# A change to a kernel

A Trainium2 kernel in raw Bass. Each change is traced through the code before it is run; then its result is given, and at the end why.

## The inputs

From the reference program:

~~~python
D_MODEL = 1024
BATCH = 1
SEQ = 256
DEPTH = 2
N_HEADS_MLA = 8
MLA_QK_NOPE = 64
MLA_QK_ROPE = 32
MLA_V = 64
MLA_Q_RANK = 768
MLA_KV_RANK = 256
MLA_QK = MLA_QK_NOPE + MLA_QK_ROPE
N_HEADS_SB = 8
SB_HEAD = 64
N_HEADS_MOBA = 8
MOBA_HEAD = 64
MOBA_BLOCK = 256
MOBA_TOPK = 3
MOBA_Q_CHUNK = 32
Q_BLOCK = 128
ROPE_THETA = 500000.0
PARTIAL_ROPE_DIM = MOBA_HEAD // 4
D_FF = 4 * D_MODEL
N_BRANCH = 3
EPS = 1e-6
NEG_INF = -1e30
W_MLA = N_HEADS_MLA * MLA_V
W_SB = N_HEADS_SB * SB_HEAD
W_MOBA = N_HEADS_MOBA * MOBA_HEAD
IN_SPLITS = (MLA_Q_RANK, MLA_KV_RANK, MLA_QK_ROPE, 3 * W_SB, 3 * W_MOBA, N_BRANCH * D_MODEL)
D_IN = sum(IN_SPLITS)
SPLIT_POINTS = [int(v) for v in np.cumsum(IN_SPLITS)[:-1]]
GRID_W = 64
CTX_LEN = 256
D_MIX = D_MODEL
W_F = D_MIX // 4
W_ATT = D_MIX // 4
W_CONV = D_MIX // 4
W_POOL = D_MIX // 4
HEAD_DIM = 64
N_HEADS = W_ATT // HEAD_DIM
N_KV_HEADS = N_HEADS // 2
GQA = N_HEADS // N_KV_HEADS
KV_DIM = N_KV_HEADS * HEAD_DIM
F_HEADS = 4
def setup_inputs(seed=0):
    out = dict(first_inputs(seed))
    for name, value in second_inputs(seed + 1).items():
        if name != "x":
            out[name + "_2"] = value
    return out
def setup_inputs(seed=0):
    import zlib
    import numpy as np
    out = dict(_drawn_inputs(seed))
    spreads = {}
    factors = {'norm1_g': 4.847,
     'q_norm_g': 8.0,
     'kv_norm_g': 8.0,
     'final_norm_g': 2.745,
     'ctx_2': 6.793,
     'b_mod_2': 2.819,
     'q_gain_2': 28.794,
     'k_gain_2': 29.594,
     'conv_b_2': 43.37,
     'pool_scale_2': 4.818}
    for name, (base, spread) in spreads.items():
        noise = np.random.default_rng([zlib.crc32(name.encode()), seed]).standard_normal(out[name].shape)
        drawn = base * np.exp(spread * noise) if base else spread * noise
        out[name] = __import__('jax').numpy.asarray(drawn.astype(out[name].dtype))
    for name, factor in factors.items():
        out[name] = (out[name] * factor).astype(out[name].dtype)
    return out
~~~

## The kernel

This version passes the check below. Parts that the changes do not touch are left out, as marked.

~~~python
from contextlib import ExitStack
import numpy as np
import concourse.bass as bass
from concourse import mybir
F32 = mybir.dt.float32
F32R = mybir.dt.float32r
BF16 = mybir.dt.bfloat16
I32 = mybir.dt.int32
ACT = mybir.ActivationFunctionType
ALU = mybir.AluOpType
AX_X = mybir.AxisListType.X
P = 128
D = 1024
KT = D // P
S = 256
TT = S // P
DEPTH = 2
HD = 64
# ... lines 19 to 22 left out
CW = 256
RAW = 5
SPLIT = 2
SLOT = KT * CW
# ... lines 27 to 31 left out
QK = 96
# ... lines 33 to 35 left out
MBQ, MBK, MBV, UQ, UKV = 11, 13, 15, 17, 21
GB, WSB, GC, WMB, GA, WMLA, WOUT, FF = 22, 26, 28, 32, 34, 38, 40, 44
FF_ORDER = [("up", 0), ("up", 1), ("down", 0), ("up", 2), ("down", 1), ("up", 3), ("down", 2), ("down", 3)]
FF_STEPS = [(kind, q, c) for kind, q in FF_ORDER for c in range(4)]
N_CHUNKS = FF + len(FF_STEPS)
PAIR_STEP = [6, 8, 10, 12, 17, 19, 21, 23, 25, 27, 29, 31]
PAIR_LAG = 2
SB, MB, MLA = range(3)
# ... lines 44 to 59 left out
def units_of(j):
    if is_down(j):
        return 0
    if j == UKV:
        return 6
    return 2 if is_out(j) else 1
RING = [sum(units_of(i) for i in range(j)) for j in range(N_CHUNKS + 1)]
DONE = [sum(max(1, units_of(i)) for i in range(j)) for j in range(N_CHUNKS + 1)]
# ... lines 68 to 98 left out
class Links:
    def __init__(self, engine, sem):
        self.engine, self.sem, self.n = engine, sem, 0
    def __call__(self, instruction):
        self.n += 1
        instruction.then_inc(self.sem, 1)
        self.engine.wait_ge(self.sem, self.n)
class Memory:
# ... lines 107 to 112 left out
    def sem(self, name):
        s = self.stack.enter_context(self.nc.semaphore(f"{self.tag}_{name}"))
        self.sems.append(s)
        return s
# ... lines 117 to 122 left out
def start_program(nc, a, keep):
    with ExitStack() as stack:
# ... lines 125 to 133 left out
        half = m.sb("half", [P, 2, S])
# ... lines 135 to 137 left out
        const_in, x_in, c_in, pos_in = (m.sem(n) for n in ("const_in", "x_in", "c_in", "pos_in"))
        pos_ready, pos_spread, turned, x_copied, c_turned = (
            m.sem(n) for n in ("pos_ready", "pos_spread", "turned", "x_copied", "c_turned"))
        c_expd, ang_ready, sin_ready, bf_ready, dve_link = (
            m.sem(n) for n in ("c_expd", "ang_ready", "sin_ready", "bf_ready", "dve_link"))
# ... lines 143 to 145 left out
        with nc.Block() as block:
            @block.sync
            def _(sp):
                sp.dma_start(k[:], a["consts1"]).then_inc(const_in, 16)
                sp.dma_start(x_tok[:], a["x"].rearrange("b (t p) d -> p (b t) d", p=P)).then_inc(x_in, 16)
                for v, src in enumerate((a["c"][0], a["c_2"][0], a["c_ctx_2"])):
                    sp.dma_start(c_rows[v * KT:(v + 1) * KT, :], src.rearrange("(k p) -> k p", p=P)).then_inc(c_in, 16)
                sp.dma_start(pos_i[:], a["positions"]).then_inc(pos_in, 16)
# ... lines 154 to 170 left out
            def _(act):
                act.wait_ge(const_in, 16)
                act.activation(keep.ident_bf[:], k[:, K_IDENT:K_IDENT + P], ACT.Copy).then_inc(bf_ready, 1)
                act.activation(keep.neg_bf[:], k[:, K_NEG:K_NEG + P], ACT.Copy).then_inc(bf_ready, 1)
                act.wait_ge(c_turned, 1)
                act.activation(c_exp[:], c_ps[:, 0:3 * KT], ACT.Exp, scale=-1.0).then_inc(c_expd, 1)
                for i in range(4):
                    act.wait_ge(turned, i + 1)
                    act.activation(keep.x[:, 2 * i:2 * i + 2, :], banks[i][:].rearrange("p (k t) -> p k t", k=2),
                                   ACT.Copy).then_inc(x_copied, 1)
                act.wait_ge(ang_ready, 1)
                act.activation(turn[:], ang[:], ACT.Sin).then_inc(sin_ready, 1)
                act.activation(half[:], ang[:], ACT.Sin, scale=0.5).then_inc(sin_ready, 1)
# ... lines 184 to 211 left out
def first_layers(nc, a, keep):
    with ExitStack() as stack:
        m = Memory(nc, stack, "first")
        raw = [m.sb(f"raw{i}", [P, SLOT]) for i in range(RAW)]
        w_hi = [m.sb(f"w_hi{i}", [P, SLOT], F32R) for i in range(SPLIT)]
        w_lo = [m.sb(f"w_lo{i}", [P, SLOT], F32R) for i in range(SPLIT)]
        h_hi = m.sb("h_hi", [P, KT, S], F32R)
        h_lo = m.sb("h_lo", [P, KT, S], F32R)
        parts = m.sb("parts", [P, 32, S], F32R)
        lat_hi, lat_lo = parts[:, 0:8, :], parts[:, 8:16, :]
        o_hi = {SB: parts[:, 16:20, :], MB: parts[:, 24:28, :], MLA: parts[:, 0:4, :]}
        o_lo = {SB: parts[:, 20:24, :], MB: parts[:, 28:32, :], MLA: parts[:, 4:8, :]}
        ff_hi = [parts[:, 0:8, :], parts[:, 16:24, :]]
        ff_lo = [parts[:, 8:16, :], parts[:, 24:32, :]]
# ... lines 226 to 241 left out
        mb_v = m.sb("mb_v", [P, TT, 512])
# ... lines 243 to 255 left out
        sums = m.sb("sums", [P, SUM_SLOTS, CW])
# ... lines 257 to 265 left out
        acc = [s_bank[0], s_bank[1], t_bank[0], o_bank]
        ssq = misc[:, 0:S]
        mod_ps = misc[:, S:S + 48]
        cols_ps = misc[:, S + 64:S + 64 + N_ROWS]
# ... lines 270 to 276 stand in the diff
        sq_ready, ssq_done, rstd_guess, ssq_used, full_ready, h_hi_made, h_ready = (
            m.sem(n) for n in ("sq_ready", "ssq_done", "rstd_guess", "ssq_used", "full_ready", "h_hi_made", "h_ready"))
        lat_scaled, lat_hi_made, lat_ready = (m.sem(n) for n in ("lat_scaled", "lat_hi_made", "lat_ready"))
        rope_swapped, rope_cos, rope_done, kpe_spread = (
            m.sem(n) for n in ("rope_swapped", "rope_cos", "rope_done", "kpe_spread"))
        scores_done, second_done, values_done = (m.sem(n) for n in ("scores_done", "second_done", "values_done"))
        z_ready, max_ready, exp_ready, prob_ready = (
            m.sem(n) for n in ("z_ready", "max_ready", "exp_ready", "prob_ready"))
        arg_ready, arg_exp, prob_t_ready, o_hi_made, o_ready = (
            m.sem(n) for n in ("arg_ready", "arg_exp", "prob_t_ready", "o_hi_made", "o_ready"))
        gate_ready, merge_added, merged_hi, merged_ready = (
            m.sem(n) for n in ("gate_ready", "merge_added", "merged_hi", "merged_ready"))
        relu_ready, relu_sqd, ff_hi_made, ff_ready = (
            m.sem(n) for n in ("relu_ready", "relu_sqd", "ff_hi_made", "ff_ready"))
        act_link, dve_link, pool_link = m.sem("act_link"), m.sem("dve_link"), m.sem("pool_link")
# ... lines 292 to 300 left out
        for j in range(N_CHUNKS):
            stream += [item for item in SUM_ORDER if SUM_STEP.get(item) == j - 2]
            stream.append(("chunk", j))
        place = {item: n for n, item in enumerate(stream)}
        def shape_of(j):
            if j == KPE:
                return KT, QK
            if UQ <= j < UKV:
                return Q_RANK // P, 2 * QK
            if j == UKV:
                return KV_RANK // P, 1024
            if is_out(j):
                return 4, 512
            return KT, CW
        def source_of(j):
            if j < QL:
                return "w_in", 0, C_SB + j * CW
            if j < KPE:
                return "w_in", 0, C_QL + (j - QL) * CW
            if j == KPE:
                return "w_in", 0, C_KPE - HD
            if j < UQ:
                return "w_in", 0, C_MB + (j - MBQ) * CW
            if j < UKV:
                return "w_uq", 0, (j - UQ) * 2 * QK
            if j == UKV:
                return "w_ukv", 0, 0
            for name, first, gates in (("w_o_sb", WSB, 1), ("w_o_moba", WMB, 2), ("w_o_mla", WMLA, 0)):
                if first - 4 <= j < first:
                    return "w_in", 0, C_GATE + gates * D + (j - first + 4) * CW
                if first <= j < first + 2:
                    return name, 0, (j - first) * 512
            if j < FF:
                return "w_out", 0, (j - WOUT) * CW
            kind, q, c = FF_STEPS[j - FF]
            return ("w_ff1", 0, q * D + c * CW) if kind == "up" else ("w_ff2", q * D, c * CW)
# ... lines 337 to 342 stand in the diff
        by_dve = [n % 3 != 1 if n < ADA_FIRST else v == 1 for n, (item, v) in enumerate(SUMS)]
        summed_no = [sum(by_dve[i] == by_dve[n] for i in range(n + 1)) for n in range(len(SUMS))]
        last_sum = {item: n for n, (item, v) in enumerate(SUMS)}
        def wait_summed(engine, n):
            engine.wait_ge(summed_dve if by_dve[n] else summed_pool, summed_no[n])
        def columns_before(j):
            return sum(item not in SUM_STEP or min(SUM_STEP[item] + SUM_LAG[v], N_CHUNKS - 1) <= j for item, v in SUMS)
        def sum_rows(engine, link, n):
# ... lines 351 to 354 left out
            w = raw[place[item] % RAW][:].rearrange("p (k c) -> p k c", k=KT)
# ... lines 356 to 364 left out
            else:
                if item[0] == "mod2":
                    wait_summed(engine, n - 1)
                link(engine.tensor_tensor(w, w, c.rearrange("p (k a) -> p k a", a=1).broadcast_to([P, KT, CW]),
                                          ALU.mult))
                for half in (4, 2):
# ... lines 371 to 375 left out
        def pair_stage(j):
            return [(n, s) for s in (2, 1, 0) for n, at in enumerate(PAIR_STEP) if at + s * PAIR_LAG == j]
        def qkv(branch):
            return {SB: (sb_q, sb_k, sb_v), MB: (mb_q, mb_k, mb_v), MLA: (mla_q, mla_k, mla_v)}[branch]
# ... lines 380 to 383 left out
        for j in range(UQ, UKV):
            ropes[j] = (mla_q[64:96, 2 * (j - UQ):2 * (j - UQ) + 2, :], 64, 96, "mla", SWAP_MLA)
        rope_no = {j: n for n, j in enumerate(sorted(ropes))}
# ... lines 387 to 390 left out
        with nc.Fori(0, DEPTH) as layer:
            with nc.Block() as block:
                @block.sync
                def _(sp):
                    one = bass.ds(layer, 1)
                    for name, at, n in (("b_ada", R_ADA, 48), ("norm1_g", R_N1, 8), ("norm2_g", R_N2, 8),
                                        ("q_norm_g", R_QN, 6), ("kv_norm_g", R_KVN, 2), ("b_mod_2", R_MOD2, N_MOD2)):
                        sp.dma_start(rows[at:at + n, :], a[name][one].rearrange("a (k p) -> (a k) p", p=P)).then_inc(
                            rows_in, 16)
                    for n, (kind, i) in enumerate(stream):
# ... lines 401 to 407 stand in the diff
                            src = a["w_ada" if kind == "ada" else "w_mod_2"][one, :, i * CW:(i + 1) * CW]
                            dst = raw[n % RAW][:].rearrange("p (k c) -> p k c", k=KT)
                        else:
                            name, r0, c0 = source_of(i)
                            nk, ncol = shape_of(i)
                            src = a[name][one, r0:r0 + nk * P, c0:c0 + ncol]
                            dst = view(raw[n % RAW], i)
# ... lines 415 to 428 stand in the diff
                        wait_summed(pe, n)
                        if kind == "ada":
                            pe.wait_ge(ssq_used, 1 + sum(j >= at for at in LAT_STEP))
# ... lines 432 to 458 left out
                    def scores(n):
                        branch, pair = n // 4, n % 4
                        q, kk, _ = qkv(branch)
                        if pair == 0:
# ... lines 463 to 466 left out
                            if branch == MLA:
                                for e in range(6):
                                    wait_evacuated(pe, RING[UKV] + e)
                                pe.wait_ge(rope_done, rope_no[UKV - 1] + 1)
                                pe.wait_ge(kpe_spread, 1)
                        for i in range(2):
# ... lines 473 to 482 left out
                            else:
                                pe.matmul(s[:, 0:P], qh[:, 0:P], kh[:, 0:P], start=True, stop=False,
                                          skip_group_check=True)
                                pe.matmul(s[:, 0:P], keep.ident_bf[:], keep.neg_bf[:], start=False, stop=True,
                                          skip_group_check=True)
                                pe.matmul(s[:, P:P + S], qh[:, P:S], kh, start=True, stop=False,
                                          skip_group_check=True)
# ... lines 490 to 492 left out
                    def second_products(n):
                        for i in range(2):
# ... lines 495 to 498 left out
                            if n // 4 == SB:
                                pe.matmul(t[:, 0:S], tri, prob[i][:, 0:S], start=True, stop=False,
                                          skip_group_check=True)
                                pe.matmul(t[:, P:S], ones, prob[i][:, S:S + P], start=False, stop=True,
                                          skip_group_check=True)
                                last = pe.matmul(t[:, S:S + P], tri, prob[i][:, S:S + P], start=True, stop=True,
                                                 skip_group_check=True)
# ... lines 506 to 509 left out
                    def values(n):
                        branch, pair = n // 4, n % 4
                        v = qkv(branch)[2]
                        if n:
                            pe.wait_ge(o_ready, n)
                        for i in range(2):
# ... lines 516 to 518 left out
                            pe.matmul(out[:, 0:S], v[:, 0, h * HD:(h + 1) * HD], prob_t[i][:, 0:S], start=True,
                                      stop=False, skip_group_check=True)
                            last = pe.matmul(out[:, P:S], v[:, 1, h * HD:(h + 1) * HD], prob_t[i][:, S:S + P],
                                             start=False, stop=True, skip_group_check=True)
                        last.then_inc(values_done, 1)
                    def bank_of(u):
# ... lines 525 to 580 stand in the diff
                            if j in (0, FF):
# ... lines 582 to 588 stand in the diff
                    for n in range(ADA_FIRST):
                        columns(n, 0)
                    for j in range(N_CHUNKS):
                        if j == FF:
# ... lines 593 to 598 left out
                            latent_squares(NORM_KV)
                        for n in range(columns_before(j - 1), columns_before(j)):
                            columns(n, j)
                        chunk(j)
# ... lines 603 to 615 stand in the diff
                                wait_evacuated(act, RING[WOUT + t // 2])
                            act.activation(sq[:, t:t + 2, :], keep.x[:, t:t + 2, :], ACT.Square).then_inc(sq_ready, 1)
                    def rstd_start(norm, dim):
                        act.wait_ge(ssq_done, norm + 1)
                        link(act.activation(rstd[:], ssq, ACT.Ln, bias=eps_col, scale=1.0 / dim))
                        act.activation(rstd[:], rstd[:], ACT.Exp, scale=-0.5).then_inc(rstd_guess, 1)
                    def h_high(n):
                        for t in range(KT):
                            act.wait_ge(full_ready, 8 * n + t + 1)
                            act.activation(h_hi[:, t, :], full[:, t, :], ACT.Copy).then_inc(h_hi_made, 1)
                    def latent_high(norm):
                        lo, hi = (0, 6) if norm == NORM_Q else (6, 8)
                        act.wait_ge(lat_scaled, norm - NORM_Q + 1)
                        for t in range(lo, hi):
                            act.activation(lat_hi[:, t, :], lat[:, t, :], ACT.Copy,
                                           scale=cols[:, R_QN + t:R_QN + t + 1]).then_inc(lat_hi_made, 1)
                    def after_scores(n):
                        if n // 4 == SB:
                            for i in range(2):
                                act.wait_ge(scores_done, 2 * n + i + 1)
                                act.activation(z_copy[i], s_bank[i][:, 0:384], ACT.Copy)
# ... lines 637 to 648 left out
                    def after_second(n):
                        for i in range(2):
# ... lines 651 to 653 left out
                            else:
                                act.wait_ge(second_done, 2 * n + i + 1)
                                act.activation(prob_t[i][:], t_bank[i][:, 0:384], ACT.Copy).then_inc(prob_t_ready, 1)
                    def after_values(n):
                        act.wait_ge(values_done, n + 1)
                        act.activation(o_hi[n // 4][:, n % 4, :], o_bank[:, 0:S], ACT.Copy).then_inc(o_hi_made, 1)
                    def evacuate(j):
                        if is_out(j) or WOUT <= j < FF or is_down(j):
                            return
                        for e in range(units_of(j)):
                            u = RING[j] + e
                            act.wait_ge(unit_done, DONE[j] + e + 1)
                            done, bank = evacuated[u % 2], dense[u % 2]
                            two = bank[:].rearrange("p (m t) -> p m t", m=2)
# ... lines 668 to 671 left out
                            elif j in (SBV, SBV + 1, MBV, MBV + 1):
                                v, c = (sb_v, j - SBV) if j < QL else (mb_v, j - MBV)
                                act.activation(v[:, :, c * CW:(c + 1) * CW], two, ACT.Copy).then_inc(done, 1)
                            elif j == KPE:
                                act.activation(kpe[64:96, :], bank[64:96, 0:S], ACT.Copy).then_inc(done, 1)
                            elif j < KPE:
                                t = 2 * (j - QL)
                                act.activation(lat[:, t:t + 2, :], two, ACT.Copy)
                                act.activation(sq[:, t:t + 2, :], two, ACT.Square).then_inc(done, 1)
                            elif j < MBV:
                                act.activation(ropes[j][0], two, ACT.Copy,
                                               scale=HEAD_SCALE if j < MBK else 1.0).then_inc(done, 1)
                            elif j < UKV:
                                act.activation(mla_q[0:QK, 2 * (j - UQ):2 * (j - UQ) + 2, :], two[0:QK], ACT.Copy,
                                               scale=MLA_SCALE).then_inc(done, 1)
                            elif j == UKV and e < 4:
                                act.activation(mla_k[0:HD, 2 * e:2 * e + 2, :], two[0:HD], ACT.Copy).then_inc(done, 1)
                            elif j == UKV:
                                act.activation(mla_v[:, e - 4, :], bank[:], ACT.Copy).then_inc(done, 1)
                            elif j < WOUT:
# ... lines 692 to 694 left out
                                act.activation(gate[:, t:t + 2, :], two, ACT.Exp, scale=-1.0).then_inc(done, 1)
                            else:
# ... lines 697 to 699 left out
                                act.activation(relu[n % 2], two, ACT.Relu).then_inc(done, 1)
                                wait_evacuated(act, u)
                                if c == 0 and q >= 2:
                                    act.wait_ge(unit_done, DONE[DOWN_END[q - 2]])
                                act.activation(ff_hi[q % 2][:, 2 * c:2 * c + 2, :], relu[n % 2],
                                               ACT.Square).then_inc(ff_hi_made, 1)
                    squares(NORM1)
# ... lines 707 to 714 stand in the diff
                            squares(NORM2)
                            rstd_start(NORM2, D)
                            h_high(1)
                        for n, stage in pair_stage(j):
                            (after_scores, after_second, after_values)[stage](n)
                        if j in LAT_STEP:
# ... lines 721 to 729 stand in the diff
                                act.wait_ge(merge_added, 4 + 2 * (j - WMLA) + e + 1)
                                act.activation(h_hi[:, t:t + 2, :], merged[:, t:t + 2, :], ACT.Copy).then_inc(
                                    merged_hi, 1)
                @block.gpsimd
                def _(pool):
# ... lines 735 to 738 left out
                    for j in range(N_CHUNKS):
# ... lines 740 to 762 left out
                            pool.tensor_tensor(relu_sq[n % 2], relu[n % 2], relu[n % 2], ALU.mult).then_inc(relu_sqd, 1)
                        for n, (item, _) in enumerate(SUMS):
                            if SUM_STEP.get(item) == j and not by_dve[n]:
                                sum_rows(pool, link, n)
# ... lines 767 to 778 stand in the diff
                        dve.wait_ge(columns_done, made)
                        dve.wait_ge(cols_ready, 1)
                        dve.tensor_tensor(mod[:, lo:hi], mod_ps[:, lo:hi], cols[:, R_ADA + lo:R_ADA + hi],
                                          ALU.add).then_inc(mod_read, 1)
# ... lines 783 to 816 left out
                    def h_low(n):
                        for t in range(KT):
                            dve.wait_ge(full_ready, 8 * n + t + 1)
                            dve.wait_ge(h_hi_made, 8 * n + t + 1)
                            dve.tensor_tensor(h_lo[:, t, :], full[:, t, :], h_hi[:, t, :].bitcast(F32),
                                              ALU.subtract).then_inc(h_ready, 1)
                    def latent_low(norm):
# ... lines 824 to 828 left out
                        for t in range(lo, hi):
                            dve.wait_ge(lat_hi_made, t + 1)
                            dve.scalar_tensor_tensor(out=lat_lo[:, t, :], in0=lat[:, t, :],
                                                     scalar=cols[:, R_QN + t:R_QN + t + 1],
                                                     in1=lat_hi[:, t, :].bitcast(F32), op0=ALU.mult,
                                                     op1=ALU.subtract).then_inc(lat_ready, 1)
# ... lines 835 to 876 left out
                    def after_values(n):
                        dve.wait_ge(o_hi_made, n + 1)
                        o = o_hi[n // 4][:, n % 4, :]
                        dve.tensor_tensor(o_lo[n // 4][:, n % 4, :], o_bank[:, 0:S], o.bitcast(F32),
                                          ALU.subtract).then_inc(o_ready, 1)
                    def evacuate(j):
# ... lines 883 to 890 left out
                        elif is_out(j):
                            first = {WSB: 0, WMB: 1, WMLA: 2}[j - j % 2]
                            dve.wait_ge(gate_ready, 4 * first + 4)
                            for e in range(2):
                                t, u = 4 * (j % 2) + 2 * e, RING[j] + e
                                dve.wait_ge(unit_done, DONE[j] + e + 1)
                                if first == 2:
                                    dve.wait_ge(merge_added, t // 2 + 1)
                                dst = gated if first else merged
# ... lines 900 to 902 left out
                        elif WOUT <= j < FF:
                            u = RING[j]
                            dve.wait_ge(unit_done, DONE[j] + 1)
                            residual(2 * (j - WOUT), dense[u % 2], 16).then_inc(evacuated[u % 2], 1)
                        elif j in UP_NO:
# ... lines 908 to 910 left out
                            dve.tensor_tensor(ff_lo[q % 2][:, 2 * c:2 * c + 2, :], relu_sq[n % 2],
                                              ff_hi[q % 2][:, 2 * c:2 * c + 2, :].bitcast(F32),
                                              ALU.subtract).then_inc(ff_ready, 1)
                        elif is_down(j) and FF_STEPS[j - FF][1] == 3:
                            c = FF_STEPS[j - FF][2]
                            dve.wait_ge(unit_done, DONE[j + 1])
                            residual(2 * c, acc[c], 40)
                    def residual(t, bank, gate_at):
                        for c in range(2):
                            last = dve.scalar_tensor_tensor(
                                out=keep.x[:, t + c, :], in0=bank[:, c * S:(c + 1) * S],
                                scalar=mod[:, gate_at + t + c:gate_at + t + c + 1], in1=keep.x[:, t + c, :],
                                op0=ALU.mult, op1=ALU.add)
# ... lines 924 to 932 stand in the diff
                            h_low(1)
                        for n, stage in pair_stage(j):
                            (after_scores, after_second, after_values)[stage](n)
                        if j in LAT_STEP:
                            latent_low(NORM_Q + LAT_STEP.index(j))
                        if j == WOUT:
# ... lines 939 to 947 stand in the diff
                        if WMLA <= j < WOUT:
                            for e in range(2):
                                t = 4 * (j - WMLA) + 2 * e
                                dve.wait_ge(merged_hi, 2 * (j - WMLA) + e + 1)
                                dve.tensor_tensor(h_lo[:, t:t + 2, :], merged[:, t:t + 2, :],
                                                  h_hi[:, t:t + 2, :].bitcast(F32), ALU.subtract).then_inc(
# ... lines 954 to 967 left out
def constants_second():
# ... lines 969 to 972 left out
    at = np.where((i[:, None] % HD) < 32, n[None, :] // GRID_W, n[None, :] % GRID_W).astype(np.float32)
# ... lines 974 to 981 left out
    for tt in range(TT):
# ... lines 983 to 985 left out
    for w, width in enumerate(POOL_WINDOWS):
# ... lines 987 to 990 left out
        for tt in range(TT):
            k[:, K2_POOL + (4 * tt + w) * S:K2_POOL + (4 * tt + w + 1) * S] = m[tt * P:(tt + 1) * P]
    return k
def second_start(nc, a, keep, keep2):
    with ExitStack() as stack:
# ... lines 996 to 1001 left out
        rows_in, ctx_in, const_in, turned, copied, cols_turned, cols_ready = (
            m.sem(n) for n in ("rows_in", "ctx_in", "const_in", "turned", "copied", "cols_turned", "cols_ready"))
        sq_ready, ssq_done, rstd_guess, act_link, dve_link = (
            m.sem(n) for n in ("sq_ready", "ssq_done", "rstd_guess", "act_link", "dve_link"))
# ... lines 1006 to 1008 left out
        with nc.Block() as block:
            @block.sync
            def _(sp):
                sp.dma_start(rows[:], a["final_norm_g"].rearrange("(k p) -> k p", p=P)).then_inc(rows_in, 16)
                sp.dma_start(ctx_tok[:], a["ctx_2"].rearrange("b (t p) d -> p (b t) d", p=P)).then_inc(ctx_in, 16)
                sp.dma_start(keep2.consts[:], a["consts2"]).then_inc(const_in, 16)
                sp.wait_ge(const_in, 16)
# ... lines 1016 to 1032 left out
            def _(act):
# ... lines 1034 to 1041 left out
                act.activation(cols[:], cols_ps[:, 0:KT], ACT.Copy).then_inc(cols_ready, 1)
                for i in range(4):
                    act.wait_ge(turned, i + 1)
                    act.activation(keep2.xc[:, 2 * i:2 * i + 2, :], banks[i][:].rearrange("p (k t) -> p k t", k=2),
                                   ACT.Copy).then_inc(copied, 1)
# ... lines 1047 to 1061 left out
def second_layer(nc, a, keep, keep2, l):
# ... lines 1063 to 1065 left out
    with ExitStack() as stack:
        m = Memory(nc, stack, f"second{l}")
        raw = [m.sb(f"raw{i}", [P, KT, W2]) for i in range(RAW2)]
        w_hi = [m.sb(f"w_hi{i}", [P, KT, W2], F32R) for i in range(SPLIT)]
        w_lo = [m.sb(f"w_lo{i}", [P, KT, W2], F32R) for i in range(SPLIT)]
        h_hi, h_lo = m.sb("h_hi", [P, KT, 2 * S], F32R), m.sb("h_lo", [P, KT, 2 * S], F32R)
        o_hi, o_lo = m.sb("o_hi", [P, KT, 2 * S], F32R), m.sb("o_lo", [P, KT, 2 * S], F32R)
# ... lines 1073 to 1104 left out
        rows_in, small_in = m.sem("rows_in"), m.sem("small_in")
        raw_in = [m.sem(f"raw_in{i}") for i in range(RAW2)]
        evacuated = [m.sem(f"evacuated{i}") for i in range(2)]
        hi_made, lo_made, unit_done, cols_turned, cols_ready, blank = (
            m.sem(n) for n in ("hi_made", "lo_made", "unit_done", "cols_turned", "cols_ready", "blank"))
        sq_ready, ssq_done, rstd_guess, ssq_used, full_ready, h_hi_made, h_ready = (
            m.sem(n) for n in ("sq_ready", "ssq_done", "rstd_guess", "ssq_used", "full_ready", "h_hi_made", "h_ready"))
        qk_scaled, qk_cos, qk_ready, k_moved = (m.sem(n) for n in ("qk_scaled", "qk_cos", "qk_ready", "k_moved"))
        qk_swapped = m.sem("qk_swapped")
        scores_done, second_done, values_done, max_ready, exp_ready, prob_ready, prob_t_ready, o_read = (
            m.sem(n) for n in ("scores_done", "second_done", "values_done", "max_ready", "exp_ready", "prob_ready",
                               "prob_t_ready", "o_read"))
        silu_exp, result_ready, o_hi_made, o_ready = (
            m.sem(n) for n in ("silu_exp", "result_ready", "o_hi_made", "o_ready"))
        act_link, dve_link = m.sem("act_link"), m.sem("dve_link")
# ... lines 1120 to 1142 left out
        def width(j):
# ... lines 1144 to 1154 left out
        def result_part(key):
# ... lines 1156 to 1161 left out
            name, first = {"pool_out": ("zp", 6), "fourier_out": ("zf", 0), "conv": ("zc", 4)}[kind]
            return silu[name][:, j, 0:T], slice(0, P), first + j, slice(0, T)
        with nc.Block() as block:
            @block.sync
            def _(sp):
                for src, at, n in ((a["norm_g_2"][l].rearrange("(k p) -> k p", p=P), R2_NORM, 8),
# ... lines 1168 to 1170 left out
                    sp.dma_start(rows[at:at + n, :], src).then_inc(rows_in, 16)
                for name, at in (("q_gain_2", R2_QG), ("k_gain_2", R2_KG)):
                    for i in range(2):
                        sp.dma_start(rows[at:at + 1, i * HD:(i + 1) * HD], a[name][l:l + 1, :]).then_inc(rows_in, 16)
                for c, i in enumerate(chunks):
                    if c >= RAW2:
                        sp.wait_ge(lo_made, c - RAW2 + 1)
# ... lines 1178 to 1181 left out
                    sp.dma_start(raw[c % RAW2][:], src.rearrange("(k p) c -> p k c", p=P)).then_inc(
                        raw_in[c % RAW2], 16)
                    if c == RAW2:
                        sp.dma_start(wf[:], a["w_fourier_2"][l].rearrange("(k p) c -> p k c", p=P)).then_inc(
                            small_in, 16)
                        sp.wait_ge(blank, 1)
# ... lines 1188 to 1192 left out
            def _(pe):
                def product(out, wh, wl, xh, xl, order):
                    for n, t in enumerate(order):
                        pe.matmul(out, wh(t), xh(t), start=n == 0, stop=False, skip_group_check=True)
                        pe.matmul(out, wh(t), xl(t), start=False, stop=False, skip_group_check=True)
                        last = pe.matmul(out, wl(t), xh(t), start=False, stop=n == len(order) - 1,
                                         skip_group_check=True)
                    return last
# ... lines 1201 to 1235 left out
                def values(n):
# ... lines 1237 to 1239 left out
                    nk = 4 - 2 * s
# ... lines 1241 to 1247 left out
                def unit(n):
# ... lines 1249 to 1252 left out
                    if kind == "w":
                        c = chunk_no[j]
                        pe.wait_ge(lo_made, c + 1)
                        wh, wl = w_hi[c % SPLIT], w_lo[c % SPLIT]
# ... lines 1257 to 1311 left out
                    last.then_inc(unit_done, 1)
# ... lines 1313 to 1324 left out
            def _(act):
                link = Links(act, act_link)
                def split(c):
                    landed(act, c)
                    if c >= SPLIT:
                        act.wait_ge(unit_done, done_at[chunks[c - SPLIT]])
                    act.activation(w_hi[c % SPLIT][:], raw[c % RAW2][:], ACT.Copy).then_inc(hi_made, 1)
# ... lines 1332 to 1341 left out
                def after_by_keys(n):
                    w = 2 * S - jobs[n][0] * S
                    for i in range(2):
                        act.wait_ge(second_done, 2 * n + i + 1)
                        act.activation(prob_t[i][:, 0:w], t_bank[i][:, 0:w], ACT.Copy).then_inc(prob_t_ready, 1)
                def high(key):
                    n = result_no[key]
                    part, r, tile, c = result_part(key)
                    act.wait_ge(result_ready, n + 1)
                    act.activation(o_hi[r, tile, c], part, ACT.Copy).then_inc(o_hi_made, 1)
                def evacuate(n):
# ... lines 1353 to 1357 left out
                    if name not in ("pool_out", "fourier_out"):
                        act.wait_ge(unit_done, n + 1)
# ... lines 1360 to 1363 left out
                    elif name == "v":
                        act.activation(v[:], bank[:].rearrange("p (t c) -> p t c", t=4), ACT.Copy).then_inc(done, 1)
# ... lines 1366 to 1368 left out
                    elif name == "up":
                        act.activation(up[:, 0:T // P, (j - 18) * P:(j - 17) * P],
                                       bank[:, 0:T].rearrange("p (t c) -> p t c", c=P), ACT.Copy).then_inc(done, 1)
                    elif name in ("uf", "cb", "cc"):
                        dst = {"uf": uf, "cb": cb, "cc": cc}[name]
                        act.activation(dst[:, j % 2, 0:T], bank[:, 0:T], ACT.Copy).then_inc(done, 1)
                    elif name == "pool_mean":
                        act.activation(dt[:, j, 0:T], bank[:, 0:T], ACT.Copy).then_inc(done, 1)
                    elif name == "fourier_head":
                        act.activation(ab[:, j, :, :], bank[:].rearrange("p (f c) -> p f c", f=2), ACT.Copy).then_inc(
# ... lines 1379 to 1429 left out
            def _(dve):
                link = Links(dve, dve_link)
                def split(c):
                    dve.wait_ge(hi_made, c + 1)
                    dve.tensor_tensor(w_lo[c % SPLIT][:], raw[c % RAW2][:],
                                      w_hi[c % SPLIT][:].bitcast(F32), ALU.subtract).then_inc(lo_made, 1)
# ... lines 1436 to 1486 left out
                def low(key):
                    n = result_no[key]
                    part, r, tile, c = result_part(key)
# ... lines 1490 to 1493 left out
                def after_values(n):
                    s, h = jobs[n]
                    part, r, _, _ = result_part(("att", n))
# ... lines 1497 to 1501 left out
                def evacuate(n):
# ... lines 1503 to 1531 left out
                    elif name in ("pool_out", "fourier_out"):
                        part = result_part((kind, j))[0]
# ... lines 1534 to 1544 left out
                def convolution(i):
# ... lines 1546 to 1553 left out
                    part = result_part(("conv", i))[0]
# ... lines 1555 to 1654 left out
~~~

## The check

Each version is built for the chip and then run in the instruction-level simulator with its race detector on. The run must end, and the outputs must be finite and agree with the reference within bounds. A version can fail by a data race, a semaphore race, a deadlock, NaN or inf, wrong values, a read of memory that it has not written, or a refusal by the build. The simulator fills memory that was never written with NaN and refuses most reads of bytes that still belong to an earlier tile.

## Change 1, to the kernel above

~~~diff
--- before.py
+++ after.py
@@ -270,7 +270,7 @@
         rows_in = m.sem("rows_in")
         raw_in = [m.sem(f"raw_in{i}") for i in range(RAW)]
         evacuated = [m.sem(f"evacuated{i}") for i in range(2)]
-        hi_made, lo_made, unit_done = (m.sem(n) for n in ("hi_made", "lo_made", "unit_done"))
+        hi_made, lo_made, half_used, unit_done = (m.sem(n) for n in ("hi_made", "lo_made", "half_used", "unit_done"))
         cols_turned, cols_ready, summed_pool, summed_dve, columns_done, mod_read, mod2_kept = (
             m.sem(n) for n in ("cols_turned", "cols_ready", "summed_pool", "summed_dve", "columns_done", "mod_read",
                                "mod2_kept"))
@@ -337,6 +337,17 @@
         def view(t, j):
             nk, nc_ = shape_of(j)
             return t[:, 0:nk * nc_].rearrange("p (k c) -> p k c", k=nk)
+        def half_columns(j, half):
+            nk, nc_ = shape_of(j)
+            n = nk // 2 * nc_
+            return slice(half * n, half * n + n)
+        def split_ahead(split, j, half):
+            if j + SPLIT < N_CHUNKS:
+                early = half_columns(j + SPLIT, 0).stop <= half_columns(j, 0).stop and units_of(j) <= 2
+                if half and not early:
+                    split(j + SPLIT, 0)
+                if half or early:
+                    split(j + SPLIT, half)
         def landed(engine, item):
             n = place[item]
             engine.wait_ge(raw_in[n % RAW], 16 * (n // RAW + 1))
@@ -401,7 +412,7 @@
                         if n >= RAW:
                             old, o = stream[n - RAW]
                             if old == "chunk":
-                                sp.wait_ge(lo_made, o + 1)
+                                sp.wait_ge(lo_made, 2 * o + 2)
                             else:
                                 wait_summed(sp, last_sum[old, o])
                         if kind != "chunk":
@@ -415,14 +426,21 @@
                         sp.dma_start(dst, src.rearrange("a (k p) c -> p (a k) c", p=P)).then_inc(raw_in[n % RAW], 16)
                 @block.tensor
                 def _(pe):
-                    def product(out, wh, wl, xh, xl, nk, start=True, stop=True, first=None):
+                    def products(j, outs, nk, first=None, frees=True, start=True, stop=True):
                         for t in range(nk):
+                            if 2 * t in (0, nk):
+                                pe.wait_ge(lo_made, 2 * j + 1 + (t > 0))
                             if first is not None:
                                 pe.wait_ge(*first(t))
-                            pe.matmul(out, wh(t), xh(t), start=start and t == 0, stop=False, skip_group_check=True)
-                            pe.matmul(out, wh(t), xl(t), start=False, stop=False, skip_group_check=True)
-                            last = pe.matmul(out, wl(t), xh(t), start=False, stop=stop and t == nk - 1,
-                                             skip_group_check=True)
+                            for n, (out, still, moving) in enumerate(outs):
+                                pe.matmul(out, still[0](t), moving[0](t), start=start and t == n == 0, stop=False,
+                                          skip_group_check=True)
+                                pe.matmul(out, still[0](t), moving[1](t), start=False, stop=False,
+                                          skip_group_check=True)
+                                last = pe.matmul(out, still[1](t), moving[0](t), start=False,
+                                                 stop=stop and t == nk - 1, skip_group_check=True)
+                            if frees and 2 * t + 2 == nk:
+                                last.then_inc(half_used, 1)
                         return last
                     def columns(n, j):
                         (kind, g), v = SUMS[n]
@@ -525,56 +543,51 @@
                         if u >= 2:
                             wait_evacuated(pe, u - 2)
                         return dense[u % 2]
-                    def by_features(out, wh, wl, xh, xl, nk, width=P, first=None, start=(True, True), stop=True):
-                        for c in range(2):
-                            last = product(out[:, c, :], lambda t: wh[:, t, c * width:(c + 1) * width],
-                                           lambda t: wl[:, t, c * width:(c + 1) * width], lambda t: xh[:, t, :],
-                                           lambda t: xl[:, t, :], nk, first=first if c == 0 else None,
-                                           start=start[c], stop=stop)
-                        return last
+                    def cut(parts_, c):
+                        return [lambda t, part=part: part[:, t, c] for part in parts_]
                     def two(bank):
                         return bank[:].rearrange("p (m t) -> p m t", m=2)
+                    def by_features(j, out, w, x, nk, width=P, **options):
+                        outs = [(out[:, c, :], cut(w, slice(c * width, (c + 1) * width)), cut(x, slice(0, S)))
+                                for c in range(2)]
+                        return products(j, outs, nk, **options)
                     def chunk(j):
-                        pe.wait_ge(lo_made, j + 1)
-                        wh, wl = view(w_hi[j % SPLIT], j), view(w_lo[j % SPLIT], j)
+                        w = [view(part[j % SPLIT], j) for part in (w_hi, w_lo)]
+                        h = (h_hi, h_lo)
                         u = RING[j]
                         if j in (SBV, SBV + 1, MBV, MBV + 1):
                             out = two(bank_of(u))
-                            for tt in range(TT):
-                                last = product(out[:, tt, :], lambda t: h_hi[:, t, tt * P:(tt + 1) * P],
-                                               lambda t: h_lo[:, t, tt * P:(tt + 1) * P], lambda t: wh[:, t, :],
-                                               lambda t: wl[:, t, :], KT)
-                            last.then_inc(unit_done, 1)
+                            outs = [(out[:, tt, :], cut(h, slice(tt * P, (tt + 1) * P)), cut(w, slice(0, CW)))
+                                    for tt in range(TT)]
+                            products(j, outs, KT).then_inc(unit_done, 1)
                         elif j == KPE:
-                            last = product(bank_of(u)[0:QK, 0:S], lambda t: wh[:, t, :], lambda t: wl[:, t, :],
-                                           lambda t: h_hi[:, t, :], lambda t: h_lo[:, t, :], KT)
-                            last.then_inc(unit_done, 1)
+                            outs = [(bank_of(u)[0:QK, 0:S], cut(w, slice(0, QK)), cut(h, slice(0, S)))]
+                            products(j, outs, KT).then_inc(unit_done, 1)
                         elif UQ <= j < UKV:
                             pe.wait_ge(lat_ready, 6)
-                            by_features(two(bank_of(u))[0:QK], wh, wl, lat_hi, lat_lo, 6, QK).then_inc(unit_done, 1)
+                            by_features(j, two(bank_of(u))[0:QK], w, (lat_hi, lat_lo), 6, QK).then_inc(unit_done, 1)
                         elif j == UKV:
                             pe.wait_ge(lat_ready, 8)
-                            kv_hi, kv_lo = lat_hi[:, 6:8, :], lat_lo[:, 6:8, :]
+                            kv = (lat_hi[:, 6:8, :], lat_lo[:, 6:8, :])
                             for e in range(4):
-                                by_features(two(bank_of(u + e)), wh[:, :, CW * e:CW * e + CW],
-                                            wl[:, :, CW * e:CW * e + CW], kv_hi, kv_lo, 2).then_inc(unit_done, 1)
-                            vh, vl = (w.rearrange("p k (h c) -> p k h c", h=8)[:, :, :, HD:P] for w in (wh, wl))
+                                by_features(j, two(bank_of(u + e)), [part[:, :, CW * e:CW * e + CW] for part in w], kv, 2,
+                                            frees=False).then_inc(unit_done, 1)
+                            values_w = [lambda t, part=part: part.rearrange("p k (h c) -> p k h c", h=8)[:, t, :, HD:P]
+                                        for part in w]
                             for tt in range(TT):
                                 out = bank_of(u + 4 + tt)[:].rearrange("p (h c) -> p h c", h=8)
-                                product(out, lambda t: kv_hi[:, t, tt * P:(tt + 1) * P],
-                                        lambda t: kv_lo[:, t, tt * P:(tt + 1) * P], lambda t: vh[:, t, :, :],
-                                        lambda t: vl[:, t, :, :], 2).then_inc(unit_done, 1)
+                                products(j, [(out, cut(kv, slice(tt * P, (tt + 1) * P)), values_w)], 2,
+                                         frees=tt == TT - 1).then_inc(unit_done, 1)
                         elif is_out(j):
                             branch = {WSB: SB, WMB: MB, WMLA: MLA}[j - j % 2]
                             pe.wait_ge(o_ready, 4 * branch + 4)
                             for e in range(2):
-                                by_features(two(bank_of(u + e)), wh[:, :, CW * e:CW * e + CW],
-                                            wl[:, :, CW * e:CW * e + CW], o_hi[branch], o_lo[branch],
-                                            4).then_inc(unit_done, 1)
+                                by_features(j, two(bank_of(u + e)), [part[:, :, CW * e:CW * e + CW] for part in w],
+                                            (o_hi[branch], o_lo[branch]), 4, frees=e == 1).then_inc(unit_done, 1)
                         elif is_down(j):
                             _, q, c = FF_STEPS[j - FF]
                             pe.wait_ge(ff_ready, 4 * q + 4)
-                            by_features(two(acc[c]), wh, wl, ff_hi[q % 2], ff_lo[q % 2], KT, start=(q == 0, False),
+                            by_features(j, two(acc[c]), w, (ff_hi[q % 2], ff_lo[q % 2]), KT, start=q == 0,
                                         stop=q == 3).then_inc(unit_done, 1)
                         else:
                             first = None
@@ -582,7 +595,7 @@
                                 first = lambda t: (h_ready, 8 * (j == FF) + t + 1)
                             if j == WOUT:
                                 first = lambda t: (merged_ready, t // 2 + 1)
-                            by_features(two(bank_of(u)), wh, wl, h_hi, h_lo, KT, first=first).then_inc(unit_done, 1)
+                            by_features(j, two(bank_of(u)), w, h, KT, first=first).then_inc(unit_done, 1)
                     pe.wait_ge(rows_in, 96)
                     pe.transpose(cols_ps, rows[:], k[0:N_ROWS, K_IDENT:K_IDENT + N_ROWS]).then_inc(cols_turned, 1)
                     sum_squares(NORM1)
@@ -603,13 +616,16 @@
                 @block.scalar
                 def _(act):
                     link = Links(act, act_link)
-                    def split(j):
+                    def split(j, half):
                         landed(act, ("chunk", j))
                         if j >= SPLIT:
-                            act.wait_ge(unit_done, DONE[j - SPLIT + 1])
-                        nk, ncol = shape_of(j)
-                        act.activation(w_hi[j % SPLIT][:, 0:nk * ncol], raw[place["chunk", j] % RAW][:, 0:nk * ncol],
-                                       ACT.Copy).then_inc(hi_made, 1)
+                            if half_columns(j, half).stop <= half_columns(j - SPLIT, 0).stop:
+                                act.wait_ge(half_used, j - SPLIT + 1)
+                            else:
+                                act.wait_ge(unit_done, DONE[j - SPLIT + 1])
+                        c = half_columns(j, half)
+                        act.activation(w_hi[j % SPLIT][:, c], raw[place["chunk", j] % RAW][:, c], ACT.Copy).then_inc(
+                            hi_made, 1)
                     def squares(norm):
                         for t in range(0, KT, 2):
                             if norm == NORM2:
@@ -707,8 +723,9 @@
                     act.wait_ge(cols_turned, 1)
                     act.activation(cols[:], cols_ps, ACT.Copy).then_inc(cols_ready, 1)
                     rstd_start(NORM1, D)
-                    split(0)
-                    split(1)
+                    for j in range(SPLIT):
+                        for half in range(2):
+                            split(j, half)
                     h_high(0)
                     for j in range(N_CHUNKS):
                         if j == FF:
@@ -721,9 +738,9 @@
                             norm = NORM_Q + LAT_STEP.index(j)
                             rstd_start(norm, (Q_RANK, KV_RANK)[norm - NORM_Q])
                             latent_high(norm)
+                        split_ahead(split, j, 0)
                         evacuate(j)
-                        if j + SPLIT < N_CHUNKS:
-                            split(j + SPLIT)
+                        split_ahead(split, j, 1)
                         if WMLA <= j < WOUT:
                             for e in range(2):
                                 t = 4 * (j - WMLA) + 2 * e
@@ -767,12 +784,11 @@
                 @block.vector
                 def _(dve):
                     link = Links(dve, dve_link)
-                    def split(j):
-                        dve.wait_ge(hi_made, j + 1)
-                        nk, ncol = shape_of(j)
-                        dve.tensor_tensor(w_lo[j % SPLIT][:, 0:nk * ncol], raw[place["chunk", j] % RAW][:, 0:nk * ncol],
-                                          w_hi[j % SPLIT][:, 0:nk * ncol].bitcast(F32), ALU.subtract).then_inc(
-                                              lo_made, 1)
+                    def split(j, half):
+                        dve.wait_ge(hi_made, 2 * j + half + 1)
+                        c = half_columns(j, half)
+                        dve.tensor_tensor(w_lo[j % SPLIT][:, c], raw[place["chunk", j] % RAW][:, c],
+                                          w_hi[j % SPLIT][:, c].bitcast(F32), ALU.subtract).then_inc(lo_made, 1)
                     def modulation(n):
                         lo, hi, made = ((0, 16, columns_before(0)), (16, 24, columns_before(WOUT)),
                                         (24, 40, columns_before(WOUT)), (40, 48, columns_before(WOUT)))[n]
@@ -924,9 +940,11 @@
                         return last
                     dve.tensor_copy(keep.mod2[:, 0], keep.mod2[:, 1]).then_inc(mod2_kept, 1)
                     norm_x(0, NORM1)
-                    split(0)
+                    split(0, 0)
+                    split(0, 1)
                     h_low(0)
-                    split(1)
+                    split(1, 0)
+                    split(1, 1)
                     for j in range(N_CHUNKS):
                         if j == FF:
                             norm_x(1, NORM2)
@@ -939,9 +957,9 @@
                             modulation(1)
                         if j == N_CHUNKS - 4:
                             modulation(3)
+                        split_ahead(split, j, 0)
                         evacuate(j)
-                        if j + SPLIT < N_CHUNKS:
-                            split(j + SPLIT)
+                        split_ahead(split, j, 1)
                         for n, (item, _) in enumerate(SUMS):
                             if SUM_STEP.get(item) == j and by_dve[n]:
                                 sum_rows(dve, link, n)
~~~

### Trace

1. Hunks in order.
   - New semaphore `half_used` in `first_layers`.
   - New helpers `half_columns` and `split_ahead`.
   - SP frees a raw slot at `lo_made >= 2*o + 2`.
   - `product` becomes `products`. It interleaves the outputs inside the t loop, waits twice on `lo_made`, and may increment `half_used`.
   - `by_features` and `chunk` are rewritten around `cut`. The dense and `acc` PSUM banks are affected.
   - ACT and DVE `split` work per half on `w_hi`, `w_lo` and `raw`.
   - The prologues and the two `split_ahead` calls around `evacuate(j)` change the issue order.

2. Order of halves against the counts. `hi_made` and `lo_made` now rise twice per chunk, and `split` on DVE waits for `2 * j + half + 1`. Could the halves run out of order? With `early` true, half=0 issues (j+2,0) and half=1 issues (j+2,1). With it false, half=0 issues nothing and half=1 issues (j+2,0) then (j+2,1). The prologue gives (0,0),(0,1),(1,0),(1,1) on both engines. The sequence is therefore monotone: chunk 0 gives counts 1 and 2, chunk 40 gives 81 and 82, and chunk 75 gives 151 and 152. The last split is j=73 → chunk 75, and j=74,75 stop at the guard.

3. PE waits. `if 2 * t in (0, nk)` with `2 * j + 1 + (t > 0)`:
   - nk=8 waits at t=0 and t=4.
   - nk=6 waits at t=0 and t=3.
   - nk=4 waits at t=0 and t=2.
   - nk=2 waits at t=0 and t=1.
   
   The halves are `nk // 2 * nc_` columns: 1024 (4x256), 384 (KPE, 4x96), 576 (UQ, 3x192), 1024 (out, 2x512) and 1024 (UKV, 1x1024). Row t of the k-major view lies in half 0 exactly when t < nk/2, so no row is read before its wait.

4. `half_used` count. `frees and 2 * t + 2 == nk` fires once per `products` call. UKV passes `frees=False` for its four feature calls and true only for tt=1. The out chunks free only at e=1, and every other kind calls once. The total is j+1 after chunk j. For nk=2 it fires at t=0 while `unit_done` goes on the t=1 matmul, so no instruction gets both increments. For UKV the freed half is row 0 after its last use, since earlier calls have been issued and the Trainium skill (TensorE) states that MATMULs complete in program order.

5. Overwriting `w_hi`. ACT takes the short wait only if `half_columns(j, half).stop <= half_columns(j - SPLIT, 0).stop`.
   - j=2: stop 1024 <= 1024, so bytes of the old first half only.
   - j=10 (KPE) over chunk 8: half 0 ends at 384 and half 1 at 768, both within 1024, so `half_used` covers both.
   - j=12 over KPE: 1024 > 384, so the full `unit_done` wait.
   - j=17 over 15: half 0 ends at 576 (short wait), half 1 at 1152 (full wait).
   - j=21 over 19: 1024 > 576, full wait.
   - j=23 over UKV: 1024 <= 1024, short wait for half 0.
   
   The PE is still reading the old second half at 1024 and above while ACT writes below 1024, so the bytes are disjoint. DVE also read the old `w_hi` first half for its subtraction. The PE waited `lo_made` at 2(j-2)+1 before raising `half_used`, so that read is ordered as well.

6. Overwriting `w_lo`. DVE waits only `hi_made`. ACT raised that after `half_used` or `unit_done`, and `half_used` hangs on the last matmul of t=nk/2-1, after every `w_lo` read of that half. In the SBV form the `w_lo` read is the second matmul and the increment is on the third, later in PE order. That closes.

7. Raw slots. Could SP reload while one half is unread? SP waits `lo_made >= 2*o+2`, which is DVE's second half. DVE waited `hi_made >= 2*o+2` for it, so ACT has read both halves. Covered.

8. PSUM accumulation bits. Old code restarted each column half; new code gives `start=start and t == n == 0`, only the first matmul in the bank. The Trainium skill (PSUM) states that a first matmul clears bits over the whole 2 KiB bank in the quadrants written, and that one without the flag overwrites where the bit is clear. For chunk 0, output 0 at t=0 clears columns 0-511 and writes 0-255. Output 1's first matmul finds 256-511 clear and overwrites. No later start in the group clears them. Both outputs span the same partitions (128, or 96 for UQ), hence the same quadrants. Interleaving with two starts would have lost a sum; one start does not.

9. Down chunks. q=0 starts once per `acc[c]` bank; q=1..3 pass start=False and add over bits still set. The old tuple `(q == 0, False)` gave the same flags, and each `acc[c]` bank is its own. The value outputs of UKV fill a whole bank as one entry, with start at t=0. Per output, the addition order hi·hi, hi·lo, lo·hi over t is unchanged.

10. Deadlock through the early split. ACT now waits `half_used >= j+1` before `evacuate(j)`. Does chunk j's first half need that evacuation? `bank_of(u)` waits for unit u-2. One-unit chunks need only older units. For out chunks e=1 needs u-1, which belongs to chunk j-1, evacuated in the previous trip. Chunk UKV would need its own u+2 drained before its freeing call, and `units_of(j) <= 2` excludes it. Down chunks wait `ff_ready`, made by the evacuation of earlier ups. Chunk WOUT waits `merged_ready`, from trips 38 and 39. Chunk FF waits `h_ready`, where `h_low(1)` precedes the split call.

11. DVE's early wait. It needs ACT's half 0. In the printed lines, ACT's pair stages and latent work for j need DVE's matching work, which also stands before `split_ahead(split, j, 0)`. ACT does not need DVE's `evacuate(j)` at this point. The SP load of chunk j+2 depends on splits and sums; the old wait for it already preceded trip j's DVE sums, and no `evacuate(j)` product feeds SP. The omitted rope lines in DVE `evacuate` are not printed; the printed users of `rope_done` are scores, not chunks.

12. Prologue. ACT issues all four halves before `h_high(0)`, needing only raw data. DVE runs split 0, then `h_low(0)`, then split 1. The PE may start chunk 0 at `lo_made` 1 and `h_ready` 1. No cycle appears.

13. Operands and names. `cut` binds `part` by default argument and `c` as its own parameter, so no late binding occurs. `values_w` yields the same [P, 8, 64] moving slices. Column slices of the 2-D `w_hi` tiles stay F32R for ACT, bitcast for DVE. `half_used` comes through `m.sem`, like the counters beside it.

14. Weighing. The riskiest new access is ACT's write of `w_hi` half 0 while the PE reads half 1 of the same slot; the stop comparison in `split` with `half_used` closes it. The single start per bank is sound under the bit rules. The early wait is kept off UKV. What remains is the unprinted rope and pool lines. The forecast is that the version runs to the end and agrees.

Verdict before the run: it passes the check (chance of passing: 90 in 100).

### Result

The version passed the check.

## Why change 1 passed

A near version failed with a data race:

~~~text
RaceCondition: Single-core race (core 0)
WRITE(first_w_hi0) without proper synchronization with prior op READ(first_w_hi0) which is PE instruction #573, but this WRITE is only synchronized with PE instructions through #571.
Prior Instruction I-1507 :  PE Matmult out=[dt.float32@first_dense0_set:[[512, 96], [1, 256]]] in=[dt.float32r@first_h_lo_set+1024:[[2048, 128], [1, 256]], dt.float32r@first_w_hi0_set+384:[[2048, 128], [1, 96]]] start_tensor_calc=False stop_tensor_calc=False tile_size=(128, 128) tile_position=(0, 0) 
[cut]
~~~

From that version to this one:

~~~diff
--- before.py
+++ after.py
@@ -344,7 +344,8 @@
         def split_ahead(split, j, half):
             if j + SPLIT < N_CHUNKS:
-                if j == UKV and half:
+                early = half_columns(j + SPLIT, 0).stop <= half_columns(j, 0).stop and units_of(j) <= 2
+                if half and not early:
                     split(j + SPLIT, 0)
-                if j != UKV or half:
+                if half or early:
                     split(j + SPLIT, half)
         def landed(engine, item):
@@ -619,5 +620,8 @@
                         landed(act, ("chunk", j))
                         if j >= SPLIT:
-                            act.wait_ge(*((unit_done, DONE[j - SPLIT + 1]) if half else (half_used, j - SPLIT + 1)))
+                            if half_columns(j, half).stop <= half_columns(j - SPLIT, 0).stop:
+                                act.wait_ge(half_used, j - SPLIT + 1)
+                            else:
+                                act.wait_ge(unit_done, DONE[j - SPLIT + 1])
                         c = half_columns(j, half)
                         act.activation(w_hi[j % SPLIT][:, c], raw[place["chunk", j] % RAW][:, c], ACT.Copy).then_inc(
~~~

The weakest place is ACT's write into a `w_hi` slot whose old chunk has a shorter first half than the new one. `half_used` only says that the PE is past `nk // 2` rows of the old chunk. The write is safe on that count only if it stays inside those rows, which `if half_columns(j, half).stop <= half_columns(j - SPLIT, 0).stop:` tests. Otherwise ACT waits for `unit_done`.

The near version chose by `half` alone. Its message gives a read of `first_w_hi0` at +384, 96 wide, with `first_h_lo` at +1024. That is KPE (8 rows of 96 columns) at t = 4, since 4*96 = 384 and 4*256 = 1024, so it belongs to KPE's second half. Row t = 3 ends at PE #571, which fits the `half_used` increment. #573 is the second matmul of t = 4. The write is likely chunk 12's first half, columns 0 to 1023, in the same slot; the message does not name it. KPE's first half ends at 384, so this version takes the `unit_done` wait there. By the code, chunks 21 and 22 over UQ chunks (1024 against 576) had the same hole; not run separately.

The deciding rule is in the code: a half-release covers only the old chunk's half. The message confirms the missing order.

On a chip. No chip run of this version is shown, and a pass in the simulator leaves that open.

The trace in hindsight. The forecast was right. Step 5 decided it: "j=12 over KPE: 1024 > 384, so the full `unit_done` wait" is the very place where the near version raced. It also names 21 over 19, but leaves 22 over 20 unlisted, where 1024 > 576 gives the full wait too. The recount gives 151 and 152 for chunk 75, and halves of 1024, 384, 576, 1024 and 1024 columns. Step 11 rests partly on left-out rope and pair-stage lines; the pass settles that doubt about a hang in the simulator. The pass also agrees with steps 8 and 9 on the single start per bank, there only.

To carry over. When a slot is released in halves and consecutive tenants differ in shape, compare the new write's extent with the extent that the old tenant's release covers, at each change of shape.
